# A change to a kernel

A Trainium2 kernel in raw Bass. Each change is traced through the code before it is run; then its result is given, and at the end why.

## The inputs

From the reference program:

~~~python
D_MODEL = 1024
BATCH = 1
SEQ = 256
DEPTH = 1
CTX_LEN = 256
GRID_W = 64
EPS = 1e-6
HG_HEADS = 4
HG_DK = 128
HG_DV = 128
HG_KDIM = HG_HEADS * HG_DK
HG_WIDTH = HG_HEADS * HG_DV
CHUNK = 32
HY_WIDTH = 512
HY_SHORT = 3
HY_EMB = 33
HY_FILTER_HIDDEN = 64
HY_FILTER_SCALE = 0.05
HY_DECAY_TARGET = 1e-2
HY_FAST_PCT = 0.3
HY_SLOW_PCT = 1.5
SPLIT_POINTS = (HG_KDIM, 2 * HG_KDIM, 3 * HG_KDIM, 3 * HG_KDIM + HG_WIDTH,
                3 * HG_KDIM + 2 * HG_WIDTH, 3 * HG_KDIM + 2 * HG_WIDTH + 3 * HY_WIDTH)
IN_WIDTH = 3 * HG_KDIM + 2 * HG_WIDTH + 3 * HY_WIDTH + 2 * D_MODEL
N_GROUPS = 4
EXPERTS_PER_GROUP = 8
TOP_K = 2
D_EXPERT = 512
F32 = jnp.float32
DEPTH_2 = 2
N_EVEN = (DEPTH_2 + 1) // 2
N_ODD = DEPTH_2 // 2
M_HEADS = 4
M_HEAD_DIM = D_MODEL // M_HEADS
M_WIDTH = M_HEADS * M_HEAD_DIM
M_CHUNK = 128
M_CONV = 3
P_WINDOWS = (2, 4, 8, 16)
P_GROUPS = len(P_WINDOWS)
P_GROUP_DIM = D_MODEL // P_GROUPS
P_WIDTH = P_GROUPS * P_GROUP_DIM
N_GATE = 4 * M_HEADS
def setup_inputs(seed=0):
    out = dict(first_inputs(seed))
    for name, value in second_inputs(seed + 1).items():
        if name != "x":
            out[name + "_2"] = value
    return out
def setup_inputs(seed=0):
    import zlib
    import numpy as np
    out = dict(_drawn_inputs(seed))
    spreads = {}
    factors = {'ctx': 7.865,
     'c_ctx': 8.0,
     'ada_b': 2.954,
     'norm1_g': 3.154,
     'hgrn_lb': 4.976,
     'hgrn_norm_g': 6.464,
     'hy_conv_b': 8.0,
     'hy_filt_b1': 3.851,
     'hy_filt_freq1': 5.291,
     'hy_filt_freq2': 6.272,
     'moe_router_g_b': 8.0,
     'moe_router_e_b': 4.723,
     'b_mod_2': 2.702,
     'g_pre_2': 3.625,
     'g_post_2': 6.809,
     'ab_mnorm_2': 8.0,
     'ab_pool_scale_2': 8.0,
     'c_sink_2': 64.0}
    for name, (base, spread) in spreads.items():
        noise = np.random.default_rng([zlib.crc32(name.encode()), seed]).standard_normal(out[name].shape)
        drawn = base * np.exp(spread * noise) if base else spread * noise
        out[name] = __import__('jax').numpy.asarray(drawn.astype(out[name].dtype))
    for name, factor in factors.items():
        out[name] = (out[name] * factor).astype(out[name].dtype)
    return out
~~~

## The kernel

This version passes the check below. Parts that the changes do not touch are left out, as marked.

~~~python
import functools
from contextlib import ExitStack
import numpy as np
import concourse.bass as bass
from concourse import mybir
F32 = mybir.dt.float32
I32 = mybir.dt.int32
ALU = mybir.AluOpType
ACT = mybir.ActivationFunctionType
AXX = mybir.AxisListType.X
P = 128
D = 1024
# ... lines 13 to 27 left out
POOLS = (2, 4, 8, 16)
PADP = 8
AH, AKV, AD = 16, 4, 64
SLOT = DT * 512
RING = 3
# ... lines 33 to 40 left out
def shape_constants():
# ... lines 42 to 82 left out
    same = s // CHUNK == q // CHUNK
# ... lines 84 to 99 left out
    for w in POOLS:
        inv.append(1.0 / (np.clip(t + w // 2, 0, T) - np.clip(t - w // 2, 0, T)))
# ... lines 102 to 113 left out
def layout(inputs):
# ... lines 115 to 121 left out
    for n, at in enumerate((0, 64, 32, 96)):
# ... lines 123 to 142 left out
    heads = [8 * m + g + 4 * half for m in range(2) for g in range(4) for half in range(2)]
    order = np.concatenate([np.arange(h * AD, (h + 1) * AD) for h in heads])
# ... lines 145 to 159 left out
class Arena:
    def __init__(self, tensor, words):
        self.tensor, self.words, self.at = tensor, words, 0
# ... lines 163 to 165 left out
        self.at = mark
    def take(self, *shape):
        n = int(np.prod(shape))
        n_even = n + n % 2
        assert self.at + n_even <= self.words, (self.at, n_even, self.words)
        flat = self.tensor[:, self.at:self.at + n]
        self.at += n_even
        if len(shape) == 1:
            return flat
        names = "abcdef"[:len(shape)]
        spec = f"p ({' '.join(names)}) -> p {' '.join(names)}"
        return flat.rearrange(spec, **{k: v for k, v in zip(names[1:], shape[1:])})
def bc(ap, shape):
    return ap.broadcast_to(shape)
def build(nc, d, out):
    ctx = ExitStack()
    with ctx:
        def sb(name, shape, dt=F32):
            return ctx.enter_context(nc.sbuf_tensor(name, shape, dt))
        def sem(name):
            return ctx.enter_context(nc.semaphore(name))
# ... lines 187 to 199 left out
        ring = sb("ring", [P, RING, SLOT])
# ... lines 201 to 207 left out
        WORK = 33300
        work = sb("work", [P, WORK])
        f_slot = [work[:, WORK - (3 + i) * SLOT // 2:WORK - (2 + i) * SLOT // 2] for i in range(4)]
        ar = Arena(work, WORK)
        bank = [ctx.enter_context(nc.psum_tensor(f"bank{i}", [P, 512], F32)) for i in range(8)]
# ... lines 213 to 216 left out
        early_slot = [work[:, WORK - (i + 1) * SLOT:WORK - i * SLOT] for i in range(N_EARLY)]
# ... lines 218 to 242 left out
        def plan(src, steps=1, held=1):
            s = min(range(RING), key=lambda s: slot_until[s][0])
            slot_turns[s] += 1
            chunks.append((src, s, slot_turns[s], slot_until[s][1]))
# ... lines 247 to 249 left out
        def plan_early(src, i):
            slot_turns[RING + i] += 1
            chunks.append((src, RING + i, slot_turns[RING + i], early_last[i]))
            early_last[i] = len(chunks) - 1
            return len(chunks) - 1
        def slot_ap(s):
            return ring[:, s, :] if s < RING else early_slot[s - RING]
        N_MOD, N_MOD_1 = 24, 4
        HOSTED = (3, 6, 5, 4, 2)
        assert N_MOD_1 + sum(HOSTED) == N_MOD
# ... lines 260 to 264 left out
        for m in range(N_MOD_1, N_MOD + 1):
            while len(in_chunk) < len(AHEAD) and AHEAD[len(in_chunk)] <= m:
                in_chunk.append(plan(d["w_in"][len(in_chunk)]))
            if m < N_MOD:
                mod_chunk.append(plan_early(mod_src(m), (m - N_MOD_1) % (N_EARLY - 1)))
        for c in range(len(in_chunk), 12):
            in_chunk.append(plan(d["w_in"][c]))
        assert len(mod_chunk) == N_MOD
# ... lines 273 to 275 left out
        moe_slots = sorted(range(RING), key=lambda s: slot_until[s][0])
        before_moe = [slot_until[s][1] for s in moe_slots]
# ... lines 278 to 283 left out
        for s, i in zip(moe_slots, range(RING)):
            slot_until[s] = (now[0] + i, "experts" if i < 2 else "experts' last")
# ... lines 286 to 290 left out
        F_POOL, NF = 24, 4
        F_AT = {n: 2 * i + (2 if i >= 12 else 0) for i, n in enumerate(AB_CTX)}
        N_F = 38
        f_in = [sem(f"f_in{i}") for i in range(NF)]
# ... lines 295 to 303 left out
        def load_chunk(sp, c):
            src, s, _, displaced = chunks[c]
            if displaced is not None:
                sp.wait_ge(*last_use[displaced])
            sp.dma_start(slot_ap(s), src).then_inc(slot_filled[s], 16)
# ... lines 309 to 395 left out
        def loads_sync(sp, c):
            if c == 0:
                sp.dma_start(X[:, :, 0:T], d["x"]).then_inc(x_in, 16)
                sp.dma_start(pos, d["pos"]).then_inc(x_in, 16)
            elif c == 1:
                sp.dma_start(X[:, :, T:T2], d["ctx"]).then_inc(ctx_in, 16)
# ... lines 402 to 472 left out
        def mod_act(act, chain):
            act.wait_ge(cvec_in, 16)
            act.wait_ge(csil_ready, 1)
            for blk in range(2):
                nc.scalar.activation(csil[:, blk, :, 0:2], cvec[:, :, 2 * blk:2 * blk + 2], ACT.Silu).then_inc(csil_ready, 1)
# ... lines 478 to 572 left out
        def proj_first(pe, c, rhs, n, modulated, extra=None):
# ... lines 574 to 577 left out
            for k in range(DT):
                pe.wait_ge(hmod, modulated(k))
                if extra is not None:
                    extra(k)
# ... lines 582 to 627 left out
        def in1_act(act, chain):
# ... lines 629 to 639 left out
            for j in range(4):
                b = next_tile(act)
                nc.scalar.activation(gS[:, j, :], b[:, 0:T], ACT.Silu).then_inc(proj_out, 1)
# ... lines 643 to 959 left out
        def merge_pe(pe):
# ... lines 961 to 964 left out
            for j in range(DT):
                if j >= 2:
                    pe.wait_ge(mix_done, j - 1)
                for half, (c, y) in enumerate(((ca, yaT), (cb, ybT))):
                    for k in range(4):
                        mm = nc.tensor.matmul(bank[4 + j % 2][:, half * T:(half + 1) * T], slot_w(c, k, j * P, (j + 1) * P), y[:, k, :],
# ... lines 971 to 1105 left out
        class Mixer:
            def __init__(self, hf, wide):
# ... lines 1108 to 1137 left out
                else:
                    assert ar.mark() <= end_raw
# ... lines 1140 to 1143 left out
                early = self.ym if wide else work[:, m_hn:m_hn + DT * T].rearrange("p (n t) -> p n t", t=T)
# ... lines 1145 to 1158 left out
        def w_wait(pe, m, n):
            if m.hf == 0:
                for i in (F_AT[n], F_AT[n] + 1):
                    pe.wait_ge(f_in[i % NF], 16 * (i // NF + 1))
# ... lines 1163 to 1167 left out
        def f_src(i):
            n = next((n for n in F_AT if F_AT[n] in (i, i - 1)), None)
            if i == F_POOL:
                return f_slot[i % NF].rearrange("p (k n) -> p k n", n=MD), d["ab_pool_w_2"].rearrange("g (k p) n -> p (g k) n", p=P)
            if i == F_POOL + 1:
                return f_slot[i % NF][:, 0:NPOOL * T].rearrange("p (g t) -> p g t", t=T), d["pool_inv"]
            words = slice((i - F_AT[n]) * SLOT // 2, (i - F_AT[n] + 1) * SLOT // 2)
            return f_slot[i % NF], (d["ab_w_in_2"][n] if n < 14 else d["ab_w_out_2"][n - 14])[:, words]
        def f_load(act, i):
            to, src = f_src(i)
            act.dma_start(to, src).then_inc(f_in[i % NF], 16)
        def f_next(act, m, i):
            if m.hf == 0:
                for j in (i + NF, i + NF + 1):
                    if j < N_F:
                        f_load(act, j)
        def w_k(m, n, k, a, b):
            if m.hf == 0:
                return f_slot[(F_AT[n] + k // 4) % NF][:, (k % 4) * 512 + a:(k % 4) * 512 + b]
            return slot_k(X_AT[n], k, a, b)
        def w_q(m, n, k, a, b):
            if m.hf == 0:
                return f_slot[(F_AT[n] + k // 8) % NF][:, (k % 8) * 256 + a:(k % 8) * 256 + b]
            return ring[:, chunks[X_AT[n]][1], k * 256 + a:k * 256 + b]
# ... lines 1192 to 1290 left out
        def pool_pe(pe, m):
            if m.hf == 0:
                pe.wait_ge(f_in[F_POOL % NF], 16 * (F_POOL // NF + 1))
                w = f_slot[F_POOL % NF].rearrange("p (k n) -> p k n", n=MD)
# ... lines 1295 to 1328 left out
        def tiles_act(act, m, n, take, split=True):
# ... lines 1330 to 1408 left out
        def z_act(act, m, hp):
            for t in range(TT):
# ... lines 1411 to 1425 left out
                nc.scalar.activation(m.sz, b[:], ACT.Silu).then_inc(a_out, 1)
# ... lines 1427 to 1430 left out
        def sil_act(act, m, b, g):
# ... lines 1432 to 1435 left out
            nc.scalar.activation(m.sil[g % 2], b[:], ACT.Silu).then_inc(a_out, 1)
# ... lines 1437 to 1634 left out
        def pool_mean_dve(dve, chain, m, g, no):
            if m.hf == 0:
                dve.wait_ge(f_in[(F_POOL + 1) % NF], 16 * ((F_POOL + 1) // NF + 1))
                inv = f_slot[(F_POOL + 1) % NF][:, 0:NPOOL * T].rearrange("p (g t) -> p g t", t=T)
# ... lines 1639 to 1641 left out
            half = POOLS[g] // 2
# ... lines 1643 to 1648 left out
            chain.link(nc.vector.tensor_tensor(o, cu[:, :, LP + half - 1:LP + half - 1 + T], cu[:, :, LP - half - 1:LP - half - 1 + T], ALU.subtract))
# ... lines 1650 to 1739 left out
        over = ar.take(1).bitcast(I32)
# ... lines 1741 to 1756 left out
        def router_pe(pe):
# ... lines 1758 to 1793 left out
            for t in range(TT):
                for half in range(2):
                    rows = slice(half * NX, (half + 1) * NX)
                    mm = nc.tensor.matmul(bank[half][:, t * NX:(t + 1) * NX], by_lane[rows, t * P:(t + 1) * P], ranked[rows, :],
# ... lines 1798 to 1801 left out
        def router_act(act, chain):
            act.dma_start(tri, d["tri"]).then_inc(tables_in, 16)
            act.dma_start(slot_no, d["slot_no"]).then_inc(tables_in, 16)
            for i in range(NF):
# ... lines 1806 to 1809 left out
                nc.scalar.copy(hrows[:, n // 2, (n % 2) * 512:(n % 2 + 1) * 512], bank[2 + n % 2][:]).then_inc(hrow_out, 1)
            act.wait_ge(rt_x, 1)
            nc.scalar.activation(ex4, ex4, ACT.Exp).then_inc(rt_e, 1)
            act.wait_ge(rt_x, 2)
            nc.scalar.activation(r3, r3, ACT.Exp).then_inc(rt_e, 1)
            head = head_act(act)
            for _ in head:
                pass
        def router_dve(dve, chain):
            L = chain.link
            V = nc.vector
            coef_dve(chain, vec("n2g"), mod1, 32, (0,))
            modulate_dve(dve, (0,))
            ones_dve(mixers[0]).then_inc(pads_ready, 1)
            ck = vec("acv").rearrange("p (w n) -> p w n", w=3)[:, :, 8:16]
            nc.vector.tensor_scalar(ck, ck, MD ** -0.5, None, ALU.mult)
            dve.wait_ge(rt_mm, TT)
            for t in range(TT):
                L(V.tensor_tensor(lg[:, t, :], bank[0][:, 64 * t:64 * t + 36], router_b[:], ALU.add))
            s4, s8 = [P, TT, 4], [P, TT, 8]
            def first_max(x, shape, mx, eq, key, hot):
                L(V.tensor_reduce(mx[:, :, 0], x, AXX, ALU.max))
                L(V.tensor_tensor(eq, x, bc(mx, shape), ALU.is_equal))
                L(V.tensor_tensor(key, eq, bc(tie[:, 0:shape[2]].unsqueeze(1), shape), ALU.mult))
                L(V.tensor_reduce(r4[:, :, 0], key, AXX, ALU.max))
                L(V.tensor_tensor(hot, key, bc(r4, shape), ALU.is_equal))
            g4 = lg[:, :, 0:4]
            first_max(g4, s4, r1, eq4, key4, oh4)
            V.tensor_tensor(ex4, g4, bc(r1, s4), ALU.subtract).then_inc(rt_x, 1)
            for g in range(NG):
                dst = el if g == 0 else tm8
                L(V.tensor_tensor(dst, lg[:, :, 4 + 8 * g:12 + 8 * g], bc(oh4[:, :, g:g + 1], s8), ALU.mult))
                if g:
                    L(V.tensor_tensor(el, el, tm8, ALU.add))
            first_max(el, s8, r1, eq8, key8, oh1)
            L(V.tensor_scalar(tm8, oh1, -BIG, None, ALU.mult))
            L(V.tensor_tensor(el, el, tm8, ALU.add))
            L(V.tensor_copy(r3, r1))
            first_max(el, s8, r1, eq8, key8, oh2)
            V.tensor_tensor(r3, r1, r3, ALU.subtract).then_inc(rt_x, 1)
            L(V.tensor_tensor(tm8, oh1, oh2, ALU.add))
            for g in range(NG):
                ins = V.tensor_tensor(member[:, :, g * NE:(g + 1) * NE], tm8, bc(oh4[:, :, g:g + 1], s8), ALU.mult)
            ins.then_inc(member_out, 1)
            dve.wait_ge(place_mm, 1)
            L(V.scalar_tensor_tensor(out=key_row[:, 0:NX], in0=bank[1][:, 0:NX], scalar=float(NX), in1=slot_no[:, 0:NX], op0=ALU.mult, op1=ALU.subtract))
            V.tensor_copy(key_row[:, NX:2 * NX], key_row[:, 0:NX]).then_inc(lane_out, 1)
            dve.wait_ge(lane_mm, 1)
            both = slice(0, 2 * NX)
            L(V.tensor_copy(key_col[both, :], bank[2][both, 0:1]))
            L(V.tensor_scalar(above[both, :], key_row[both, 0:NX], key_col[both, :], None, ALU.is_gt))
            L(V.tensor_reduce(rank[both, :], above[both, :], AXX, ALU.add))
            V.tensor_scalar(ranked[both, :], slot_no[both, 0:NX], rank[both, :], None, ALU.is_equal).then_inc(lane_out, 1)
            dve.wait_ge(lane_mm, 2)
            L(V.tensor_copy(ids, bank[3][:, 0:NX]))
            L(V.tensor_scalar(last_col[:, 0:1], bank[3][:, NX:NX + 1], float(NX * CAP_WIDE + 1), None, ALU.is_ge))
            L(V.tensor_scalar(last_col[:, 1:2], bank[3][:, NX + N_WIDE:NX + N_WIDE + 1], float(NX * CAP_SLIM + 1), None, ALU.is_ge))
            V.tensor_tensor(over, last_col[:, 0:1], last_col[:, 1:2], ALU.max).then_inc(ids_out, 1)
            dve.wait_ge(rt_e, 2)
            L(V.tensor_reduce(r2[:, :, 0], ex4, AXX, ALU.add))
            L(V.tensor_scalar(r1, r3, 1.0, None, ALU.add))
            L(V.tensor_tensor(r2, r2, r1, ALU.mult))
            L(V.reciprocal(r2, r2))
            L(V.tensor_tensor(r3, r2, r3, ALU.mult))
            L(V.tensor_tensor(oh1, oh1, bc(r2, s8), ALU.mult))
            L(V.tensor_tensor(oh2, oh2, bc(r3, s8), ALU.mult))
            L(V.tensor_tensor(oh1, oh1, oh2, ALU.add))
            for g in range(NG):
                L(V.tensor_tensor(comb[:, :, g * NE:(g + 1) * NE], oh1, bc(oh4[:, :, g:g + 1], s8), ALU.mult))
            dve.wait_ge(place_mm, 2)
            L(V.tensor_tensor(by_expert[:, :, 0:NX], bank[0][:, 0:2 * NX].rearrange("p (t e) -> p t e", e=NX), member, ALU.mult))
            V.tensor_copy(by_expert[:, :, NX:2 * NX], comb).then_inc(lane_out, 1)
            dve.wait_ge(lane_mm, 3)
            V.tensor_copy(by_lane[both, :], bank[2][both, 0:T]).then_inc(lane_out, 1)
            dve.wait_ge(lane_mm, 4)
            L(V.tensor_scalar(place.rearrange("p t e -> p (t e)"), bank[0][:, 0:2 * NX], -1.0, None, ALU.add))
            L(V.tensor_copy(comb_s.rearrange("p t e -> p (t e)"), bank[1][:, 0:2 * NX]))
        ar.to(m_moe)
        moe_ring_free = sem("moe_ring_free")
        wg, wu, wd = d["moe_w_gate"], d["moe_w_up"], d["moe_w_down"]
# ... lines 1890 to 1914 stand in the diff
        pick_ready = sem("pick_ready")
        rows_stored = [sem(f"rows_stored{i}") for i in range(2)]
        row_id_out, rows_in, rows_scaled = sem("row_id_out"), sem("rows_in"), sem("rows_scaled")
        expert_rows = nc.dram_tensor("expert_rows", (NPASS * P, D), F32).ap()
        token_rows = (acc, hrows)
        def expert_src(w, e):
            s = w[e:e + 1] if isinstance(e, int) else w[bass.ds(e, 1), :, :]
            return s.rearrange("e p n -> p (e n)")
        def half_src(w, e, half):
            return w[bass.ds(e, 1), :, half * HALF:(half + 1) * HALF].rearrange("e p n -> p (e n)")
        def sparse_sync(sp):
            for p, (first, experts) in enumerate(PASSES):
                e = [sp.value_load(ids[0:1, first + i:first + i + 1], min_val=0, max_val=NX - 1) for i in range(experts)]
                for j, w in enumerate((wg, wu, wd)):
                    for half in range(2):
                        n = 6 * p + 2 * j + half
                        for i in range(experts):
# ... lines 1932 to 1938 stand in the diff
            for _ in range((FILL_FOUR if PASSES[p][1] == 4 else FILL_TWO)[i]):
                next(body, None)
        def start(body):
            for _ in range(4):
                next(body, None)
        def finish(body):
            for _ in body:
                pass
        def moe_sync(sp):
            sp.wait_ge(stage_done, 3 * 4)
            sp.wait_ge(ids_out, 1)
            v = sp.value_load(over[0:1, 0:1], min_val=0, max_val=1)
            with sp.If(v == 0):
                sparse_sync(sp)
            with sp.Else():
                sp.wait_ge(stage_done, 3 * 5)
                dense_sync(sp)
        def counts():
            return [dict(x) for x in (turns, norm_use, mod_use)]
        def set_back(to):
            for x, y in zip((turns, norm_use, mod_use), to):
                x.update(y)
        def moe_pe(pe):
            v = pe.value_load(over[0:1, 0:1], min_val=0, max_val=1)
            at = counts()
            with pe.If(v == 0):
                sparse_pe(pe, body_pe(pe))
            after = counts()
            set_back(at)
            with pe.Else():
                dense_pe(pe)
                pe.wait_ge(acc_out, 4 * NX)
                finish(body_pe(pe))
            assert counts() == after
        def moe_act(act, chain):
            v = act.value_load(over[0:1, 0:1], min_val=0, max_val=1)
            at, n = counts(), chain.n
            with act.If(v == 0):
                sparse_act(act, body_act(act, chain))
            after, n_after = counts(), chain.n
            set_back(at)
            chain.n = n
            with act.Else():
                dense_act(act)
                finish(body_act(act, chain))
            assert counts() == after and chain.n == n_after
        def moe_dve(dve, chain):
            v = dve.value_load(over[0:1, 0:1], min_val=0, max_val=1)
            at, n = counts(), chain.n
            with dve.If(v == 0):
                sparse_dve(dve, body_dve(dve, chain), chain)
            after, n_after = counts(), chain.n
            set_back(at)
            chain.n = n
            with dve.Else():
                dense_dve(dve, chain)
                finish(body_dve(dve, chain))
            assert counts() == after and chain.n == n_after
        def row_ids_dve(dve, chain):
            L = chain.link
            V = nc.vector
            shape = [P, TT, NX]
            rows = bc(lane_row.unsqueeze(1), shape)
            L(V.tensor_scalar(spot, place, 0.0, None, ALU.is_ge))
            L(V.tensor_tensor(spot_w, place, rows, ALU.add))
            L(V.tensor_scalar(spot_w, spot_w, 1.0, None, ALU.add))
            L(V.tensor_tensor(spot, spot, spot_w, ALU.mult))
            for j in range(2):
                L(V.tensor_reduce(row_of[:, j, :], spot, AXX, ALU.max))
                L(V.tensor_tensor(spot_w, spot, bc(row_of[:, j, :].unsqueeze(2), shape), ALU.is_equal))
                L(V.tensor_tensor(spot_w, spot_w, comb_s, ALU.mult))
                L(V.tensor_reduce(row_w[:, j, :], spot_w, AXX, ALU.add))
                if j == 0:
                    L(V.tensor_tensor(spot_w, spot, bc(row_of[:, j, :].unsqueeze(2), shape), ALU.is_lt))
                    L(V.tensor_tensor(spot, spot, spot_w, ALU.mult))
            L(V.tensor_scalar(row_of, row_of, -1.0, 0.0, ALU.add, ALU.max))
            V.tensor_scalar(row_id, row_of, float(NPASS * P - 1), None, ALU.min).then_inc(row_id_out, 1)
        def rows_pool(pool):
            pool.wait_ge(row_id_out, 1)
            for i in range(2):
                pool.wait_ge(rows_stored[i], 16 * (NPASS // 2))
            for t in range(TT):
                for j in range(2):
                    pool.indirect_dma_start(out=token_rows[j][:, t, :], out_offset=None, in_=expert_rows,
                                            in_offset=bass.IndirectOffsetOnAxis(ap=row_id[:, j, t:t + 1], axis=0)).then_inc(rows_in, 16)
        def sparse_pe(pe, body):
            def gather(p):
                pe.wait_ge(pick_ready, p + 1)
                if p >= 2:
                    pe.wait_ge(py_out, 2 * p - 2)
                for k in range(DT):
                    for t in range(TT):
                        mm = nc.tensor.matmul(bank[2 + k // 4][:, (k % 4) * P:(k % 4 + 1) * P], hrows[:, t, k * P:(k + 1) * P], pick[:, t, :],
                                              start=(t == 0), stop=(t == 1), skip_group_check=True)
                    if k % 4 == 3:
                        mm.then_inc(gath_mm, 1)
            def project(p, b, n, at):
# ... lines 2036 to 2042 stand in the diff
                            mm = nc.tensor.matmul(bank[b][rows, :], gath[:, k, rows], half_slot[(load_at[n + half] + e) % NHALF][:, (k % 4) * 512:(k % 4 + 1) * 512],
                                                  start=(k == 0), stop=(k == DT - 1), skip_group_check=True)
                    mm.then_inc(step_used, 1)
                    if at + half < 3:
                        fill(body, p, at + half)
            def down(p, n):
# ... lines 2049 to 2055 stand in the diff
                                rows = slice(e * w, (e + 1) * w)
                                at = (f % 2) * D + side * 512
                                mm = nc.tensor.matmul(bank[2 + side][rows, :], phid_t[:, f, rows], half_slot[(load_at[n + half] + e) % NHALF][:, at:at + 512],
                                                      start=(f == 0), stop=(f == 3), skip_group_check=True)
                    mm.then_inc(step_used, 1)
                    fill(body, p, 5 + half)
            gather(0)
            start(body)
            for p in range(NPASS):
                pe.wait_ge(gath_out, 2 * p + 2)
                project(p, 0, 6 * p, 0)
                project(p, 1, 6 * p + 2, 2)
                if p < NPASS - 1:
                    gather(p + 1)
                fill(body, p, 3)
                pe.wait_ge(hid_out, p + 1)
                for f in range(4):
                    mm = nc.tensor.transpose(bank[0][:, f * P:(f + 1) * P], phid[:, f * P:(f + 1) * P], ident[:])
                mm.then_inc(phid_mm, 1)
                fill(body, p, 4)
                if p < NPASS - 1:
                    pe.wait_ge(gath_out, 2 * p + 4)
                pe.wait_ge(phid_t_out, p + 1)
                down(p, 6 * p + 4)
                fill(body, p, 7)
                fill(body, p, 8)
            finish(body)
        def sparse_act(act, body):
            def take_gathered(p):
                act.wait_ge(gath_mm, 2 * p + 1)
                nc.scalar.copy(gath[:, 0:4, :].rearrange("p k s -> p (k s)"), bank[2][:]).then_inc(gath_out, 1)
            take_gathered(0)
            start(body)
            for p in range(NPASS):
# ... lines 2090 to 2097 stand in the diff
                    act.wait_ge(step_used, 6 * p + 4)
                    take_gathered(p + 1)
                fill(body, p, 3)
                act.wait_ge(phid_mm, p + 1)
                nc.scalar.copy(phid_t.rearrange("p f s -> p (f s)"), bank[0][:]).then_inc(phid_t_out, 1)
                fill(body, p, 4)
                fill(body, p, 5)
                act.wait_ge(step_used, 6 * p + 6)
                if p >= 2:
                    act.wait_ge(rows_stored[p % 2], 16 * (p // 2))
                nc.scalar.copy(py[:, p % 2, 0:512], bank[2][:]).then_inc(py_out, 1)
                fill(body, p, 6)
                act.wait_ge(py_out, 2 * p + 2)
                act.dma_start(expert_rows[p * P:(p + 1) * P, :], py[:, p % 2, :]).then_inc(rows_stored[p % 2], 16)
                for i in (7, 8):
                    fill(body, p, i)
            finish(body)
            act.wait_ge(rows_in, 16 * 4)
            for t in range(TT):
                nc.scalar.activation(acc[:, t, :], acc[:, t, :], ACT.Copy, scale=row_w[:, 0, t:t + 1]).then_inc(rows_scaled, 1)
        def sparse_dve(dve, body, chain):
            def take_gathered(p):
                dve.wait_ge(gath_mm, 2 * p + 2)
                nc.vector.tensor_copy(gath[:, 4:8, :].rearrange("p k s -> p (k s)"), bank[3][:]).then_inc(gath_out, 1)
            def slots(p, x):
                first, experts = PASSES[p]
                w = P // experts
                return x.rearrange("p t (e w) -> p t e w", e=experts), [P, TT, experts, w], first, experts, w
            def make_pick(p):
                o, shape, first, experts, w = slots(p, pick)
                nc.vector.tensor_tensor(o, bc(slot_no[:, 0:w].unsqueeze(1).unsqueeze(1), shape), bc(place[:, :, first:first + experts].unsqueeze(3), shape),
                                        ALU.is_equal).then_inc(pick_ready, 1)
            make_pick(0)
            take_gathered(0)
            make_pick(1)
            start(body)
            for p in range(NPASS):
                for i in (0, 1, 2):
# ... lines 2136 to 2142 stand in the diff
                    take_gathered(p + 1)
                fill(body, p, 3)
                if p < NPASS - 2:
                    make_pick(p + 2)
                if p == 0:
                    row_ids_dve(dve, chain)
                fill(body, p, 4)
                fill(body, p, 5)
                dve.wait_ge(step_used, 6 * p + 6)
                if p == NPASS - 1:
                    nc.vector.sem_inc(moe_ring_free, 1)
                if p >= 2:
                    dve.wait_ge(rows_stored[p % 2], 16 * (p // 2))
                nc.vector.tensor_copy(py[:, p % 2, 512:1024], bank[3][:]).then_inc(py_out, 1)
                fill(body, p, 6)
                for i in (7, 8):
                    fill(body, p, i)
            finish(body)
            for t in range(TT):
                dve.wait_ge(rows_scaled, t + 1)
                nc.vector.scalar_tensor_tensor(out=acc[:, t, :], in0=hrows[:, t, :], scalar=row_w[:, 1, t:t + 1], in1=acc[:, t, :], op0=ALU.mult, op1=ALU.add)
        ar.to(m_moe)
        hid = ar.take(2, 4, T)
# ... lines 2166 to 2172 stand in the diff
        def head_pe(pe):
            gates_pe(pe, mixers[0])
            yield
            yield from tiles_pe(pe, mixers[0], Q[0])
        def head_act(act):
            gate_in_act(act, mixers[0])
            for pair in range(2):
                b = a_take(act)
                if pair == 1:
                    f_next(act, mixers[0], F_AT[Q[0]])
                raw_act(act, mixers[0], b, pair)
                yield
        def body_pe(pe):
            m = mixers[0]
            yield from tiles_pe(pe, m, K[0])
            yield from rows_pe(pe, m, V[0])
            yield from gate_cols_pe(pe, m)
            for hp in range(2):
                if hp:
                    yield from tiles_pe(pe, m, Q[1])
                    yield from tiles_pe(pe, m, K[1])
                    yield from rows_pe(pe, m, V[1])
                yield from mlstm_pe(pe, m, 2 * hp)
                yield from mlstm_pe(pe, m, 2 * hp + 1)
                yield from rows_pe(pe, m, O[hp])
                yield from rows_pe(pe, m, Z[hp])
                yield from heads_pe(pe, m, hp)
            for c in range(2):
                yield from tiles_pe(pe, m, PU[c])
            yield
            yield from pool_pe(pe, m)
            for c in range(2):
                yield from tiles_pe(pe, m, PG[c])
            yield from out_pe(pe, m)
        def body_act(act, chain):
            m = mixers[0]
            gate_exp_act(act, chain, m)
            yield from tiles_act(act, m, K[0], raw_act)
            yield from va_act(act, m, 0)
            yield from gate_cols_act(act, m)
            for hp in range(2):
                if hp:
                    yield from tiles_act(act, m, Q[1], raw_act)
                    yield from tiles_act(act, m, K[1], raw_act)
                    yield from va_act(act, m, 1)
                yield from mlstm_act(act, m, 2 * hp)
                yield from mlstm_act(act, m, 2 * hp + 1)
                yield from o_act(act, m, hp)
                yield from z_act(act, m, hp)
                yield
            for c in range(2):
                yield from pu_act(act, m, c)
            for g in range(NPOOL + 1):
                yield
            for c in range(2):
                yield from pg_act(act, m, c)
            yield from out_act(act, m)
        def gates_in_dve(dve, chain, m):
            dve.wait_ge(a_out, a_seen())
            nc.vector.scalar_tensor_tensor(out=m.gt[1], in0=m.gt[0], scalar=-1.0, in1=m.gt[0], op0=ALU.mult, op1=ALU.min).then_inc(g_neg, 1)
        def body_dve(dve, chain):
            m = mixers[0]
            gates_in_dve(dve, chain, m)
            conv_dve(dve, chain, m, 0)
            yield
            gate_scan_dve(dve, chain, m)
            conv_dve(dve, chain, m, 1)
            yield
            gate_max_dve(dve, chain, m)
            conv_dve(dve, chain, m, 2)
            yield
            gate_arg_dve(dve, chain, m)
            yield
            conv_dve(dve, chain, m, 3)
            a_seen(2)
            yield
            yield
            yield
            yield
            yield from gate_cols_dve(dve, chain, m)
# ... lines 2253 to 2274 left out
        def dense_sync(sp):
            def put(j, src):
                sp.dma_start(ring[:, moe_slots[j % RING], :], src).then_inc(dense_filled[j % RING], 16)
# ... lines 2278 to 2280 left out
            sp.wait_ge(gate_mm, 2)
            put(3, expert_src(wd, 0))
            sp.wait_ge(up_mm, 2)
            put(4, expert_src(wu, 1))
            with sp.Fori(2, NX) as e:
                for j, (w, back) in enumerate(((wg, 0), (wd, 1), (wu, 0))):
                    if j == 0:
                        sp.wait_ge(gate_mm, e * 2)
                    elif j == 1:
                        sp.wait_ge(down_mm, e * 4 - 4)
                    else:
                        sp.wait_ge(up_mm, e * 2)
                    put(2 + j, expert_src(w, e - back if back else e))
            sp.wait_ge(gate_mm, 2 * NX)
            put(n_moe - 1, expert_src(wd, NX - 1))
        def dense_pe(pe):
            def filled(j, n):
                pe.wait_ge(dense_filled[j % RING], n)
            def narrow(slot, b0, signal):
                for f in range(4):
                    for k in range(DT):
                        mm = nc.tensor.matmul(bank[b0 + f // 2][:, (f % 2) * T:(f % 2) * T + T], ring[:, slot, k * 512 + f * P:k * 512 + (f + 1) * P],
# ... lines 2303 to 2305 left out
            def down(slot, buf, acc_wait):
                for n in range(4):
                    t, half = n // 2, n % 2
                    acc_wait(n)
                    for f in range(4):
                        mm = nc.tensor.matmul(bank[4 + n][:], hid[:, buf, f, t * P:(t + 1) * P], ring[:, slot, f * 1024 + half * 512:f * 1024 + half * 512 + 512],
                                              start=(f == 0), stop=(f == 3))
                    mm.then_inc(down_mm, 1)
            s = [moe_slots[j % RING] for j in range(RING + 2)]
# ... lines 2315 to 2320 left out
            def expert(e, first_time, buf):
                filled(2, e * 16 + (uses(2) - 16))
                pe.wait_ge(silu_out, e * 2)
                narrow(s[2], 0, gate_mm)
                filled(3, e * 16 + (uses(3) - 16))
                pe.wait_ge(hid_out, e * 2)
# ... lines 2327 to 2334 left out
            pe.wait_ge(hid_out, 2 * NX)
            down(moe_slots[(n_moe - 1) % RING], (NX - 1) % 2, lambda n: pe.wait_ge(acc_out, 4 * NX + n + 1 - 8))
        def dense_act(act):
            def expert(e, buf, first_time):
                for b in range(2):
                    act.wait_ge(gate_mm, e * 2 + (b + 1))
                    if not first_time:
                        act.wait_ge(hid_out, e * 2 + (b + 1 - 4))
                    nc.scalar.activation(sig[:, buf, b, :], bank[b][:], ACT.Silu).then_inc(silu_out, 1)
# ... lines 2344 to 2350 left out
        def dense_dve(dve, chain):
            def hidden(e, buf):
                for b in range(2):
                    dve.wait_ge(silu_out, e * 2 + (b + 1))
                    dve.wait_ge(up_mm, e * 2 + (b + 1))
                    nc.vector.tensor_tensor(hid[:, buf, :, :].rearrange("p f t -> p (f t)")[:, b * 512:(b + 1) * 512], sig[:, buf, b, :],
                                            bank[2 + b][:], ALU.mult).then_inc(hid_out, 1)
            def gather(e, guard):
                for n in range(4):
                    t, half = n // 2, n % 2
# ... lines 2361 to 2363 left out
                    a = acc[:, t, half * 512:(half + 1) * 512]
# ... lines 2365 to 2467 left out
        assert ar.mark() <= m_att_end
# ... lines 2469 to 2471 left out
        assert ar.mark() <= mixers[1].m_kv_end
# ... lines 2473 to 2634 left out
        def in3_pe(pe):
# ... lines 2636 to 2671 left out
            assert turned[0] == 10
        def in3_act(act, chain):
# ... lines 2674 to 2686 left out
            for n in range(8):
                b = next_tile(act)
                nc.scalar.activation(az[:, n, :], b[:, 0:T], ACT.Silu).then_inc(proj_out, 1)
# ... lines 2690 to 2836 left out
        def _(sp):
            for c in range(N_FIRST):
                load_chunk(sp, c)
                loads_sync(sp, c)
            moe_sync(sp)
            last_use["experts"] = (moe_ring_free, 1)
            last_use["experts' last"] = (moe_ring_free, 2)
            for j in range(len(second)):
                load_chunk(sp, AT_SECOND + j)
            for k in range(DT):
                sp.wait_ge(x_new, 2 * DT + k + 1)
                sp.dma_start(out[:, k, :], X[:, k, 0:T]).then_inc(out_done, 16)
            sp.wait_ge(stage_done, 3 * N_STAGES)
            sp.wait_ge(out_done, 16 * DT)
# ... lines 2851 to 2861 left out
~~~

## The check

Each version is built for the chip and then run in the instruction-level simulator with its race detector on. The run must end, and the outputs must be finite and agree with the reference within bounds. A version can fail by a data race, a semaphore race, a deadlock, NaN or inf, wrong values, a read of memory that it has not written, or a refusal by the build. The simulator fills memory that was never written with NaN and refuses most reads of bytes that still belong to an earlier tile.

## Change 1, to the kernel above

~~~diff
--- before.py
+++ after.py
@@ -1890,25 +1890,26 @@
         PASSES = [(N_WIDE + 4 * i, 4) for i in range((NX - N_WIDE) // 4)] + [(2 * i, 2) for i in range(N_WIDE // 2)]
         NPASS = len(PASSES)
         HALF = SLOT // 2
-        NHALF = 8
+        NHALF, N_EXTRA = 9, 3
+        NSTEP = 5
         gath = ar.take(DT, P)
         pick = ar.take(TT, P)
         spot = ar.take(TT, NX)
         spot_w = ar.take(TT, NX)
-        psig = ar.take(512)
         phid = ar.take(512)
         phid_t = ar.take(4, P)
         py = acc
         m_experts = ar.mark()
-        extra = work[:, WORK - 2 * HALF:WORK].rearrange("p (s w) -> p s w", w=HALF)
-        half_slot = [ring[:, s, i * HALF:(i + 1) * HALF] for s in moe_slots for i in range(2)] + [extra[:, i, :] for i in range(2)]
-        step_in = [sem(f"step_in{i}") for i in range(4)]
+        extra = [work[:, WORK - n * HALF:WORK - (n - 1) * HALF] for n in (2, 1, NF + N_EXTRA)]
+        ring_half = [ring[:, s, i * HALF:(i + 1) * HALF] for s in moe_slots for i in range(2)]
+        half_slot = ring_half[4:6] + extra[0:1] + ring_half[0:4] + extra[1:3]
+        step_in = [sem(f"step_in{i}") for i in range(NSTEP)]
         step_used = sem("step_used")
         load_at, filled_to = [], []
         for p, (_, experts) in enumerate(PASSES):
             for i in range(6):
                 load_at.append(load_at[-1] + PASSES[(6 * p + i - 1) // 6][1] if load_at else 0)
-                filled_to.append(16 * experts + (filled_to[-4] if len(filled_to) >= 4 else 0))
+                filled_to.append(16 * experts + (filled_to[-NSTEP] if len(filled_to) >= NSTEP else 0))
         gate_mm, up_mm, down_mm, silu_out, hid_out = sem("gate_mm"), sem("up_mm"), sem("down_mm"), sem("silu_out"), sem("hid_out")
         gath_mm, phid_mm = sem("gath_mm"), sem("phid_mm")
         gath_out, phid_t_out, py_out = sem("gath_out"), sem("phid_t_out"), sem("py_out")
@@ -1932,7 +1933,7 @@
                             at = load_at[n] + i
                             if at >= NHALF:
                                 sp.wait_ge(step_used, step_of[at - NHALF] + 1)
-                            sp.dma_start(half_slot[at % NHALF], half_src(w, e[i], half)).then_inc(step_in[n % 4], 16)
+                            sp.dma_start(half_slot[at % NHALF], half_src(w, e[i], half)).then_inc(step_in[n % NSTEP], 16)
         step_of = [n for n in range(6 * NPASS) for _ in range(PASSES[n // 6][1])]
         FILL_FOUR, FILL_TWO = (2, 2, 2, 2, 2, 2, 2, 1, 1), (0, 0, 0, 1, 0, 1, 0, 0, 0)
         def fill(body, p, i):
@@ -2036,7 +2037,7 @@
                 experts = PASSES[p][1]
                 w = P // experts
                 for half in range(2):
-                    pe.wait_ge(step_in[(n + half) % 4], filled_to[n + half])
+                    pe.wait_ge(step_in[(n + half) % NSTEP], filled_to[n + half])
                     for k in range(4 * half, 4 * half + 4):
                         for e in range(experts):
                             rows = slice(e * w, (e + 1) * w)
@@ -2049,7 +2050,7 @@
                 experts = PASSES[p][1]
                 w = P // experts
                 for half in range(2):
-                    pe.wait_ge(step_in[(n + half) % 4], filled_to[n + half])
+                    pe.wait_ge(step_in[(n + half) % NSTEP], filled_to[n + half])
                     for f in range(2 * half, 2 * half + 2):
                         for side in range(2):
                             for e in range(experts):
@@ -2090,8 +2091,8 @@
                 fill(body, p, 0)
                 act.wait_ge(step_used, 6 * p + 2)
                 if p:
-                    act.wait_ge(hid_out, p)
-                nc.scalar.activation(psig, bank[0][:], ACT.Silu).then_inc(silu_out, 1)
+                    act.wait_ge(phid_mm, p)
+                nc.scalar.activation(phid, bank[0][:], ACT.Silu).then_inc(silu_out, 1)
                 fill(body, p, 1)
                 fill(body, p, 2)
                 if p < NPASS - 1:
@@ -2136,7 +2137,7 @@
                     fill(body, p, i)
                 dve.wait_ge(step_used, 6 * p + 4)
                 dve.wait_ge(silu_out, p + 1)
-                nc.vector.tensor_tensor(phid, psig, bank[1][:], ALU.mult).then_inc(hid_out, 1)
+                nc.vector.tensor_tensor(phid, phid, bank[1][:], ALU.mult).then_inc(hid_out, 1)
                 if p == NPASS - 1:
                     nc.vector.sem_inc(moe_ring_free, 1)
                 else:
@@ -2166,7 +2167,7 @@
         sig = ar.take(2, 2, 512)
         ar.to(m_experts)
         mixers = [Mixer(0, False)]
-        assert ar.at <= WORK - (2 + NF) * HALF, ar.at - WORK + (2 + NF) * HALF
+        assert ar.at <= WORK - (N_EXTRA + NF) * HALF, ar.at - WORK + (N_EXTRA + NF) * HALF
         ar.to(m_cst)
         mixers.append(Mixer(1, True))
         mixers[0].yo = work[:, mixers[1].m_kw_end - DT * T:mixers[1].m_kw_end].rearrange("p (n t) -> p n t", t=T)
~~~

### Trace

1. The diff, hunk by hunk.
 - 1890: `NHALF` goes 8 to 9, with `N_EXTRA` = 3 and `NSTEP` = 5. `psig` (512 words) is removed, so `phid`, `phid_t` and `m_experts` move down. `extra` gains a third half at `WORK - 7*HALF`, `half_slot` is reordered, `step_in` has 5 semaphores and `filled_to` looks back 5.
 - 1932, 2036, 2049: `% 4` becomes `% NSTEP` at the increment and both waits.
 - 2090: Silu of `bank[0]` goes to `phid` and waits `phid_mm >= p`, not `hid_out >= p`.
 - 2136: the DVE multiply runs in place on `phid`.
 - 2166: the assertion bound becomes `WORK - 7*HALF`.

2. Slot list. `ring_half` has 6 entries. `ring_half[4:6] + extra[0:1] + ring_half[0:4] + extra[1:3]` is 2+1+4+2 = 9, matching `NHALF`. Indices 0,1 are the halves of `moe_slots[2]`; 2 is the extra at `WORK - 2*HALF`; 3..6 are `moe_slots[0]` and `[1]`; 7 is the extra at `WORK - HALF`; 8 is the new one. Each is a [P, 2048] slice, the same shape as `half_src`, so the DMA operands keep their form.

3. Addresses of the new half. HALF = 2048 and WORK = 33300, so it is words 18964..21012. `f_slot[3]` is `WORK - 6*HALF`..`WORK - 5*HALF` = 21012..23060 and `f_slot[0]` ends at `WORK - 2*HALF`. The new half touches `f_slot[3]` end to end without overlap, and the old two extras lie above `f_slot[0]`. Mixer 0 must end at or below 18964, which the new assertion checks. Its total is not printed; `psig` returns 512 words and the bound falls by 2048, so 1536 words of earlier slack are needed. That sum cannot be formed.

4. Do the five semaphores mix increments of two steps? Step n+5 shares the semaphore of step n.
 - Two-expert passes: `load_at[n+5] = load_at[n] + 10`. Its first load waits for the step of `load_at[n] + 10 - 9 = load_at[n] + 1`, which is step n, so `step_used >= n + 1`. PE raised that after meeting its wait for step n.
 - Four-expert passes: the distance is 20, and 20 - 9 = 11 lies in step n+2, later still.
 - Across the change from four to two the distance is between 10 and 20, so the subtracted index is at or beyond step n.
 - First trips: loads 0..8 go unguarded. They are steps 0, 1 and one load of step 2 in a four-expert pass, all on different semaphores.
 With four semaphores and nine halves the distance 8 would have missed; with five it closes.

5. Values waited. `filled_to[n] = 16*experts + filled_to[n-5]`: with four experts, steps 0..4 give 64, step 5 gives 128 and step 10 gives 192. In the two-expert part each use adds 32. All loads of one step are awaited as one full sum, which the Trainium skill requires of DMA completion counts. The increment and both waits use the same modulus.

6. Reuse and progress. Load `at` waits `step_of[at - 9] + 1`. Load 9 (step 2) waits `step_used >= 1`, before refilling index 0 last read by step 0. Load 36 waits for load 27's step, 6. A step has at most four loads, so `at - 9` is always in an earlier step; PE's step n never waits for itself. PE indexes `(load_at[n + half] + e) % NHALF`, the same formula as the load. The increment sits on the last matmul, and the Trainium skill says matmuls complete in program order. No cycle.

7. Release of the ring after the last pass. Across all passes there are 6*32 = 192 loads, whatever `N_WIDE` is. The last pass, two experts, has loads 180..191. 180 % 9 = 0, so steps 0..3 take indices 0..7, and the down steps take 188→8, 189→0, 190→1, 191→2. `moe_slots[0]` and `[1]` are indices 3..6, loads 183..186, used by steps 1..3. The first `sem_inc(moe_ring_free, 1)` follows `step_used >= 6*p + 4`, so those are finished. Indices 0 and 1 (`moe_slots[2]`, "experts' last") are finished by `step_used >= 6*p + 6`, before the second. The reordering matches the release points.

8. First fills. `moe_sync` waits `stage_done >= 12` and `ids_out`; the first nine loads have no other guard. The first eight in the old list already covered all three ring slots under the same waits, so their order among themselves makes no new case. For index 8, earlier tenants are early weight slots, if `N_EARLY` reaches 4, and arena tiles of stages 1 to 4, which `stage_done >= 12` covers. Router work still runs after `ids_out`: mixer 0 ends below 18964, and the router's own arena tiles likely lie below the new half. The allocation lines themselves are left out.

9. `phid` chain. Pass p: ACT writes `phid` after `step_used >= 6*p + 2` and `phid_mm >= p`. `phid_mm` is on the last transpose of pass p-1, the last reader of the old `phid`; that transpose followed `hid_out >= p`, so the DVE write is earlier too. DVE then waits `silu_out >= p + 1`, multiplies by `bank[1]` in place and raises `hid_out`; PE waits `hid_out >= p + 1` before transposing. For p = 1 the values are `phid_mm` 1, `silu_out` 2, `hid_out` 2. The operand overlap is exact and element by element, with one PSUM input, which VectorE allows.

10. Does dropping the `hid_out` wait on ACT free `bank[0]` early? ACT reads that bank; PE overwrites it with transposes only after `hid_out >= p + 1`, which follows `silu_out`. Next pass's projection follows `phid_t_out`, after ACT's copy. Closed by `pe.wait_ge(phid_t_out, p + 1)`.

11. Moved tiles. From `m_moe`: 1024+256+64+64+512+512 = 2432 words, formerly 2944. Mixer 0 starts 512 words lower, and `head_act` writes some of it during the router. Router temporaries above `m_moe` could meet it only beyond 2432 words; the printed ones are a few hundred words at most each, and their allocation is left out. `hid` and `sig` span 4096 words from `m_moe`, so the dense branch's overlap into mixer 0 grows from 1152 to 1664 words. That matters only if `over` is 1 and tiles written during the router lie there, which is not printed.

12. `mixers[0].yo` is a direct slice ending at `mixers[1].m_kw_end`, outside the new assertion. If it covers 18964..21012, is it written while weights still use index 8? The output stage is last in the body. Writes in `finish(body)` follow `step_used >= 6*p + 6` on both ACT and DVE, so they are ordered after load 188's use in step 4. A write from within a fill would not be, but the offset and yield counts are left out.

13. Weighing. The counted protocol holds on every trip. The riskiest new access is the DMA into words 18964..21012, closed by the assertion below, `f_slot[3]` above and the two waits in `moe_sync`. What remains is the unseen room for mixer 0 (a build refusal), then `yo`. The forecast is that the version passes.

Verdict before the run: it passes the check (chance of passing: 77 in 100).

### Result

The version passed the check. It also gave the right result on a Trainium2 chip.

## Why change 1 passed

A near version failed with a data race:

~~~text
RaceCondition: Single-core race (core 0)
WRITE(ring) without proper synchronization with prior op WRITE(ring) that updates step_in3 to 608, but this WRITE only waited on step_in3 >= 576. Both are SDMA packets (numbered per (queue, engine) ring, over the whole run, in the order their producers registered them): prior is packets on HWDGE queue of SP (qSPDynamicHW) engines 0,1,2,3,4,5,6,7,8,9,10,11,12,13,14,15 (#232 on engine 0); current is packets on HWDGE queue of SP (qSPDynamicHW) engines 0,1,2,3,4,5,6,7,8,9,10,11,12,13,14,15 (#235 on engine 0): same ring (engine 0), but no packet from #232 up to (not including) #235 carries DMB or W [cut]
[cut]
~~~

From that version to this one:

~~~diff
--- before.py
+++ after.py
@@ -1902,5 +1902,6 @@
         m_experts = ar.mark()
         extra = [work[:, WORK - n * HALF:WORK - (n - 1) * HALF] for n in (2, 1, NF + N_EXTRA)]
-        half_slot = [ring[:, s, i * HALF:(i + 1) * HALF] for s in moe_slots for i in range(2)] + extra
+        ring_half = [ring[:, s, i * HALF:(i + 1) * HALF] for s in moe_slots for i in range(2)]
+        half_slot = ring_half[4:6] + extra[0:1] + ring_half[0:4] + extra[1:3]
         step_in = [sem(f"step_in{i}") for i in range(NSTEP)]
         step_used = sem("step_used")
~~~

The easiest place to break is handing ring slots back while the last pass still loads weights. Its last four halves, loads 188 to 191, go to indices 8, 0, 1, 2 modulo 9. The first `nc.vector.sem_inc(moe_ring_free, 1)` follows `step_used >= 6 * p + 4`, before the down steps finish. It frees the slots marked "experts", `moe_slots[0]` and `[1]`; "experts' last" waits for the second increment, after `6 * p + 6`.

In `half_slot = ring_half[4:6] + extra[0:1] + ring_half[0:4] + extra[1:3]`, indices 0 and 1 are `moe_slots[2]`, and 8 and 2 are extras. So no down load lands in a slot freed early.

The near version put `moe_slots[0]` at indices 0 and 1 and `moe_slots[1]` at 2 and 3. Loads 189, 190 and 191 then fell into slots freed at `moe_ring_free >= 1`. The message fits if `N_WIDE`, which is not printed, is 8: 608 is then the final sum of `step_in3`, at step 58 (7 steps of 64, 5 of 32), and 576 is its sum at step 53. The prior write is likely load 189 and the current one a later `load_chunk`; the message does not name them. The deciding rule, from code and message: a slot that PE reads may be refilled only after a wait covering its last load and read.

The trace in hindsight. The forecast was right. Step 7 decided it: loads 189 and 190 in `moe_slots[2]`, loads 183 to 186 used before the first release. The remark in step 8 that router tiles "lie below the new half" is an inference from unprinted allocations; steps 3, 11 and 12 likewise rested on left-out lines for mixer 0's size, the router tiles and `yo`. The result settles the build assertion and shows no race in the branch that ran; the dense overlap of step 11 is not shown to have run. Step 13 named the new work half as riskiest, whereas the near failure lay in the ring order that step 7 closed.

To carry over. When the number of rotating buffers changes, recompute which physical slots the last loads occupy and compare them with the release that lets the next stage overwrite each slot.
